# A change to a kernel

A Trainium2 kernel in raw Bass. Each change is traced through the code before it is run; then its result is given, and at the end why.

## The inputs

From the reference program:

~~~python
D_MODEL = 2048
BATCH = 1
SEQ = 256
DEPTH = 2
N_MIXERS = 2
N_LAYERS_A = (DEPTH + 1) // 2
N_LAYERS_B = DEPTH // 2
DSA_PATTERNS = ((128, 1), (512, 4), (2048, 16))
DSA_GROUPS = len(DSA_PATTERNS)
DSA_HEADS = 16
DSA_HEAD_DIM = 128
DSA_WIDTH = DSA_HEADS * DSA_HEAD_DIM
DSA_BLOCK = 128
DSA_IN = 3 * DSA_GROUPS * DSA_WIDTH + DSA_WIDTH
MLA_HEADS = 16
MLA_Q_RANK = 512
MLA_KV_RANK = 512
MLA_NOPE = 128
MLA_ROPE = 64
MLA_V = 128
MLA_WIDTH = MLA_HEADS * MLA_V
MLA_IN = MLA_Q_RANK + MLA_KV_RANK + MLA_ROPE + MLA_WIDTH
MLA_QBLOCK = 128
ROPE_THETA = 10000.0
RMS_EPS = 1e-6
LN_EPS = 1e-5
DEEPNORM_ALPHA = (2 * DEPTH) ** 0.25
DEEPNORM_BETA = (8 * DEPTH) ** -0.25
CHUNK = 64
EPS = 1e-6
NEG = -1e30
CONV_K = 4
HD_A = 128
W_A = D_MODEL // 2
H_A = W_A // HD_A
LOOKBACK = 8
BAND = (LOOKBACK + 1) * CHUNK
REL_MAX = 256
H_B = 4
W_B = D_MODEL // 2
HD_B = W_B // H_B
FORGET_BIAS = 3.0
W_C = D_MODEL // 2
N_BLK_C = 8
BLK_C = W_C // N_BLK_C
C_RG = 8.0
HD_D = 128
def setup_inputs(seed=0):
    out = dict(first_inputs(seed))
    for name, value in second_inputs(seed + 1).items():
        if name != "x":
            out[name + "_2"] = value
    return out
def setup_inputs(seed=0):
    import zlib
    import numpy as np
    out = dict(_drawn_inputs(seed))
    spreads = {}
    factors = {'mla_q_norm': 8.0,
     'mla_kv_norm': 8.0,
     'ev_qn_gain_2': 8.0,
     'ev_kn_gain_2': 8.0,
     'ev_rel_bias_2': 4.734,
     'od_conv_c_b_2': 4.293,
     'od_gate_b_2': 6.961,
     'od_onorm_2': 3.558}
    for name, (base, spread) in spreads.items():
        noise = np.random.default_rng([zlib.crc32(name.encode()), seed]).standard_normal(out[name].shape)
        drawn = base * np.exp(spread * noise) if base else spread * noise
        out[name] = jnp.asarray(drawn.astype(out[name].dtype))
    for name, factor in factors.items():
        out[name] = (out[name] * factor).astype(out[name].dtype)
    return out
~~~

## The kernel

This version passes the check below. Parts that the changes do not touch are left out, as marked.

~~~python
from contextlib import ExitStack, contextmanager
import math
import numpy as np
import concourse.bass as bass
import concourse.mybir as mybir
F32 = mybir.dt.float32
F32R = mybir.dt.float32r
I32 = mybir.dt.int32
ALU = mybir.AluOpType
ACT = mybir.ActivationFunctionType
AX = mybir.AxisListType
ds = bass.ds
P = 128
D = 2048
S = 256
TB = S // P
KT = D // P
N = 512
HALF = N // 2
# ... lines 20 to 39 left out
def index(i):
    return i if isinstance(i, Index) else Index(i)
class Program:
# ... lines 43 to 56 left out
    def track(self, name):
        t = Track(self, name)
        self.tracks.append(t)
        return t
    def put(self, eng, fn, *after, signal=None, inc=1, by_itself=None):
        self.items[eng].append(("op", list(flat(after)), fn, signal, inc, by_itself))
    def emit(self, name, eng):
        for t in self.tracks:
            t.close()
            for key, owner in t.owner.items():
                if t.repeats and owner == name:
                    eng.sem_inc(t.sem(key), t.per[key])
        self._emit(eng, self.items[name], {})
    def _emit(self, eng, items, seen):
        for it in items:
# ... lines 72 to 78 left out
            _, after, fn, sem, inc, by_itself = it
            looped = False
            waits = {}
            for t in after:
# ... lines 83 to 89 left out
                if key not in waits or waits[key][1].b < val.b:
                    waits[key] = (t.track.sem(sem_[1]), val)
            for key, (s, val) in waits.items():
# ... lines 93 to 95 left out
                eng.wait_ge(s, val.v)
# ... lines 97 to 100 left out
            if sem:
                r.then_inc(sem[0].sem(sem[1]), inc)
# ... lines 103 to 112 left out
        self.track, self.key, self.step, self.n = track, key, step, n
# ... lines 114 to 116 left out
        st = self.step
        return (self.track.name, key), Index(st.b * per + n, st.loop if st.a else None, st.a * per)
class Track:
# ... lines 120 to 123 left out
    def sem(self, key):
        return self.sems[key]
    def own(self, key, eng):
        if key not in self.sems:
            self.sems[key] = self.prog.ctx.enter_context(self.prog.nc.semaphore(f"{self.name}_{key}"))
# ... lines 129 to 140 left out
    def do(self, eng, fn, *after, sem=None, inc=1, name=None, by_itself=None):
        key = sem or eng
        self.own(key, eng)
        self.count[key] = self.count.get(key, 0) + inc
        tok = Tok(self, key, self.step, self.count[key])
        if name:
            self.names[name] = (key, self.count[key])
        self.prog.put(eng, fn, *after, signal=(self, key), inc=inc, by_itself=by_itself)
        return tok
    def at(self, step, name):
        return Tok(self, None, index(step), name)
def quiet(side):
    for _ in side:
        pass
def paced(side, n):
    for _ in side:
        for _ in range(n):
            yield
def build_program(nc, a, out, layers=(0, 1, 2, 3)):
    pe, act, dve, pool = nc.tensor, nc.scalar, nc.vector, nc.gpsimd
    ctx = ExitStack()
    with ctx:
        pr = Program(nc, ctx)
        def sb(name, shape, dt=F32):
            return ctx.enter_context(nc.sbuf_tensor(name, shape, dt))
        raw = sb("raw", [P, 4, 4, N])
        whi = sb("whi", [P, 4, 2, N], F32R)
        wlo = sb("wlo", [P, 4, 2, N], F32R)
        xh = sb("xh", [P, KT, S], F32R)
        xl = sb("xl", [P, KT, S], F32R)
        x = sb("x", [P, TB, D])
        y = sb("y", [P, TB, D])
        ident = sb("ident", [P, P])
        ones = sb("ones", [P, P])
        nhalf = sb("nhalf", [P, 64])
        small = sb("small", [P, 256])
# ... lines 177 to 180 left out
        vec = sb("vec", [P, 256])
        cosb = sb("cosb", [P, TB, 64])
        sinb = sb("sinb", [P, TB, 64])
        WORK = 19200
        work = sb("work", [P, WORK])
        ps = ctx.enter_context(nc.psum_tensor("ps", [P, 8, N], F32))
# ... lines 187 to 202 left out
        t_ident = c.do("pool", lambda: pool.affine_select(
# ... lines 204 to 224 left out
        def stream(units, side=None, step=None, last=False):
# ... lines 226 to 228 left out
            if not ring.started:
                for k in range(AHEAD):
                    split(index(step), k)
            step = index(step)
            ring.started = True
            ring.step = step
            t = None
            for j, (halves, n, mm, waits, done) in enumerate(units):
# ... lines 237 to 243 stand in the diff
                        split(step, k + AHEAD)
                    hi, lo = (v[:, :, 0:n] for v in slot(k))
                    for l in range(2):
# ... lines 247 to 249 left out
                        if l == 0 and side is not None:
# ... lines 251 to 266 left out
        IN_ORDER = tuple(range(KT // 2))
        def unit(w, cols, j, bank, waits, tx=None, done=None, pairs=IN_ORDER):
# ... lines 269 to 283 left out
            return (halves, n, lambda s, l, hi, lo: products(
                xh, xl, 4 * j + 2 * s + l, l, hi, lo, n, bank, j == 0 and s + l == 0, j == 3 and s + l == 2),
                [waits if j == 0 else [], tx[2 * j:2 * j + 2] if tx else []], done)
        def project(w, cols, bank, waits, side=None, step=None, last=False, tx=None, pairs=IN_ORDER):
            return stream([unit(w, cols, j, bank, waits, tx, None, pairs) for j in range(4)], side, step, last)
        def transposed(tr, src, nk, dh, dl, waits, gain=None, wait_bank=None, banks=(4, 5, 6, 7)):
            freed = [wait_bank] * len(banks)
            tok = []
            for g in range(nk // 2):
                b = banks[g % len(banks)]
                def tp(g=g, b=b):
                    for l in range(2):
                        for tb in range(TB):
                            m = pe.transpose(ps[:, b, (l * TB + tb) * P:(l * TB + tb + 1) * P],
                                             src(tb, 2 * g + l), ident[:, :])
                    return m
                t = tr.do("pe", tp, waits(g) if callable(waits) else waits if g == 0 else [],
                          freed[g % len(banks)], t_ident)
                if gain is None:
                    pv = ps[:, b, :].rearrange("p (l t) -> p l t", l=2)
                    hh, ll = dh[:, 2 * g:2 * g + 2, :], dl[:, 2 * g:2 * g + 2, :]
                    th = tr.do("act", lambda hh=hh, pv=pv: act.copy(hh, pv), t)
                    tl = tr.do("dve", lambda hh=hh, ll=ll, pv=pv: dve.tensor_tensor(
                        ll, pv, hh.bitcast(F32), ALU.subtract), t, th)
                else:
                    ops = []
                    for l in range(2):
                        k = 2 * g + l
                        ops.append((ps[:, b, l * S:(l + 1) * S], dh[:, k, :], dl[:, k, :], gain[:, k:k + 1]))
                    for pv, hh, _, gg in ops:
                        th = tr.do("act", lambda hh=hh, pv=pv, gg=gg: act.activation(
                            hh, pv, ACT.Copy, scale=gg), t)
                    for pv, hh, ll, gg in ops:
                        tl = tr.do("dve", lambda hh=hh, ll=ll, pv=pv, gg=gg: dve.scalar_tensor_tensor(
                            out=ll, in0=pv, scalar=gg, in1=hh.bitcast(F32), op0=ALU.mult,
                            op1=ALU.subtract), t, th)
                freed[g % len(banks)] = tl
                tok.append([th, tl])
            return tok
# ... lines 323 to 326 left out
        def root_inverse(tr, dst, src, k, eps, scale, waits):
            t = tr.do("dve", lambda: dve.tensor_scalar(dst, src, scale, eps, ALU.mult, ALU.add), waits)
# ... lines 329 to 335 left out
        def load(name, dst, src, *after, scattered=False):
            return pr.track("ld_" + name).do("pool", lambda: pool.dma_start(
                dst, src(), allow_slow_non_contiguous=scattered), *after,
# ... lines 339 to 345 stand in the diff
                ("gb", a["od_gate_b_2"][0].rearrange("(c p) -> c p", p=P), 16),
                ("lam", a["od_lambda_2"][0].rearrange("(c p) -> c p", p=P), 8),
                ("ev", a["ev_norm_2"][0].rearrange("(c p) -> c p", p=P), 16),
# ... lines 349 to 352 left out
        setup = pr.track("setup")
        vrows = y[:, 0, 0:2 * P].rearrange("p (g c) -> p g c", g=2)
        col, at, tl = {}, 0, []
        t_vz = setup.do("dve", lambda: dve.memset(vrows, 0.0))
        for name, src, n in rows:
            g = 0 if at < 96 else 1
            o = at if g == 0 else at - 96
            tl.append(setup.do("sp", lambda g=g, o=o, n=n, src=src: nc.sync.dma_start(
# ... lines 361 to 369 stand in the diff
            def __init__(self, tr, step, n):
                self.tr, self.step, self.n, self.tok = tr, index(step), n, {}
                tr.begin(step)
            def do(self, eng, stage, h, fn, *after, **kw):
                t = self.tr.do(eng, fn, *after, name=f"{stage}{h}", **kw)
                self.tok[stage, h] = t
                return t
# ... lines 377 to 380 left out
            def prior(self, name):
                return self.tr.at(self.step + -1, name)
        def attend(hd, h, scores, ready, parts, scale, nblk, tbank, pt, pv, fin, sc, gap=1):
            mx, nb, den, rden = (sc[:, 2 * i:2 * i + 2] for i in range(4))
            t = hd.do("pe", "sc", h, scores, ready, hd.before("mask", h), hd.before("pt", h))
            for tb, (s_, m_, w_) in enumerate(parts):
                t1 = hd.do("dve", "mask", h, lambda s_=s_, m_=m_, w_=w_, tb=tb: dve.tensor_tensor_reduce(
                    w_, s_, m_() if callable(m_) else m_, 1.0, LOWEST, ALU.add, ALU.max, mx[:, tb:tb + 1]),
                    t, hd.before("tp", h), hd.before("fin", h),
                    by_itself=lambda: dve.memset(small[:, 255:256], 0.0))
            t2 = hd.do("dve", "nb", h, lambda: dve.tensor_scalar(nb, mx, -scale, None, ALU.mult), t1)
# ... lines 392 to 409 left out
        def gates(name, w, c0, y0, nslab, waits, scratch, side=None, half=None, tx=None):
# ... lines 411 to 413 left out
            def two_slabs(i):
                tr.begin(i + 1)
                for s in range(2):
                    free = tr.at(i, f"g{s}")
                    tm = project(w, [((i * (2 * N)) + (c0 + s * N), N)], 2 * s, [waits, free],
# ... lines 419 to 428 left out
        def gate_out(tr, name, src, c, n, ready, scratch, scratch_free, half=None):
            if half is None:
                tr.do("act", lambda: act.activation(y[:, :, ds(c.v, n)], src, ACT.Copy, scale=0.5), ready)
                t = tr.do("act", lambda: act.activation(scratch, src, ACT.Tanh, scale=0.5), ready, scratch_free)
            else:
                for tb in range(TB):
                    tr.do("act", lambda tb=tb: act.activation(
                        y[:, tb, ds(c.v, n)], src[:, tb], ACT.Copy, scale=half[:, tb:tb + 1]), ready)
                for tb in range(TB):
                    t = tr.do("act", lambda tb=tb: act.activation(
                        scratch[:, tb], src[:, tb], ACT.Tanh, scale=half[:, tb:tb + 1]), ready, scratch_free)
            return tr.do("dve", lambda: dve.scalar_tensor_tensor(
                out=y[:, :, ds(c.v, n)], in0=scratch, scalar=1.0, in1=y[:, :, ds(c.v, n)],
                op0=ALU.add, op1=ALU.mult), t, name=name)
        def last_product(name, w, side, early, end, free, alpha, last, pairs=IN_ORDER):
# ... lines 444 to 476 left out
        def layer_norm(layer, ready, free):
# ... lines 478 to 486 left out
            tv = tr.do("pool", lambda: pool.tensor_tensor(rstd[:, :], rstd[:, :], nhalf[:, 0:TB], ALU.pow),
                       tv, t_const)
            tv = tr.do("dve", lambda: dve.scalar_tensor_tensor(
                out=hrstd[:, :], in0=mv[:, :, 0], scalar=-1.0, in1=rstd[:, :], op0=ALU.mult, op1=ALU.mult), tv, t)
            out_ = []
# ... lines 492 to 511 left out
        def scaled_out(tr, dst, src, *after, name=None):
            for tb in range(TB):
                t = tr.do("act", lambda tb=tb: act.activation(
                    dst(tb), src(tb), ACT.Copy, scale=rstd[:, tb:tb + 1]), *after, name=name)
            return t
        def rope_tables(cosa, sina, base):
            tr = pr.track("rope")
            FA, FB = 64, 32
            F = FA + FB
            c_ = Carve(base)
            inv, pos = c_(F), c_(TB)
            ang, kk, r, rc, m = (c_(TB, F) for _ in range(5))
# ... lines 524 to 529 stand in the diff
                    ang[:, tb], inv, pos[:, tb:tb + 1], None, ALU.mult), t, ti)
            two_pi = 2 * math.pi
            c1 = 6.28125
            c2 = float(np.float32(math.floor((two_pi - c1) * 2.0 ** 22) / 2.0 ** 22))
            c3 = two_pi - c1 - c2
            magic = 1.5 * 2.0 ** 23
            t = tr.do("dve", lambda: dve.tensor_scalar(kk, ang, 1 / two_pi, magic, ALU.mult, ALU.add), t)
            t = tr.do("dve", lambda: dve.tensor_scalar(kk, kk, magic, None, ALU.subtract), t)
            src = ang
            for cc in (c1, c2, c3):
# ... lines 540 to 549 left out
            for tb in range(TB):
                for half in range(2):
                    sg = -1.0 if half == 0 else 1.0
                    for hh in range(2):
# ... lines 554 to 556 left out
                        tr.do("act", lambda tb=tb, hh=hh, o=o, sg=sg: act.activation(
                            sina[:, 2 * tb + hh, o], r[:, tb, 0:FA], ACT.Sin, scale=sg), t)
                    o = slice(half * FB, half * FB + FB)
# ... lines 560 to 572 stand in the diff
            PAIRS = 8
            PACE0 = 2
            c_ = Carve()
            h = c_(10, TB, HALF)
            t1, t2 = c_(4, P), c_(4, P)
            qk = c_(6, 2, S)
            vb = c_(G, TB, HALF)
            zs = c_(TB, HALF)
            sm = c_(9 * P)
            pt = c_(9 * P)
# ... lines 583 to 588 stand in the diff
            m0 = mask[:, 0:G * P].rearrange("p (g k) -> p g k", g=G)
            m1 = mask[:, G * P:].rearrange("p (g k) -> p g k", g=G)
            tm = tr.do("pool", lambda: pool.memset(mask, 0.0))
            it = t2.rearrange("p a b -> p (a b)")[:, 0:S].bitcast(I32)
            for g, dil in ((1, 4), (2, 16)):
                t = tr.do("dve", lambda dil=dil: dve.tensor_scalar(it, iv, dil - 1, None, ALU.bitwise_and), t, tm)
                t = tr.do("dve", lambda g=g: dve.tensor_scalar(m0[:, g], it[:, 0:P], 1.0, NEG, ALU.min, ALU.mult), t, tm)
                t = tr.do("dve", lambda g=g: dve.tensor_scalar(m1[:, g], it, 1.0, NEG, ALU.min, ALU.mult), t, tm)
            for g in range(G):
                t = causal(tr, m0[:, g], P, 0, t)
                t = causal(tr, m1[:, g], S, P, t)
# ... lines 600 to 606 stand in the diff
            BLOCKS = [(0, 0), (0, 1), (0, 2), (1, 0), (1, 1), (1, 2), (2, 0), (2, 1), (2, 2), (3, 0)]
            ROT = [0, 1, 3, 4, 6, 7]
            def pair_projection(pair, side, base):
                ev.begin(pair + 1)
                for s in range(5):
                    cols = [(pair * HALF + (3 * g + t) * D, HALF) for g, t in BLOCKS[2 * s:2 * s + 2]]
                    b = 2 * (s % 2)
                    free = ev.at(pair + 1, f"out{s - 2}") if s >= 2 else \
                        ev.at(pair, "out4" if s == 0 else "out3")
                    tm = project(w, cols, b, [free], side, step=(pair * 5) + (base + s), tx=tx)
                    dst = h[:, 2 * s:2 * s + 2].rearrange("p b t c -> p t b c")
                    src = ps[:, b:b + 2, :].rearrange("p t (b c) -> p t b c", b=2)
                    took = [tr.at(pair, f"took{k}") for k in (2 * s, 2 * s + 1)]
                    if s < 4:
                        ev.do("act", lambda dst=dst, src=src: act.copy(dst, src), tm, took, name=f"out{s}")
                    else:
                        ev.do("act", lambda: act.copy(h[:, 8], ps[:, 0:2, 0:HALF]), tm, took)
                        ev.do("act", lambda: act.activation(h[:, 9], ps[:, 0:2, HALF:N], ACT.Copy, scale=0.5),
                              tm, took, name="out4")
            def pair_attention(pair):
# ... lines 627 to 632 left out
                tz = tr.do("dve", lambda: dve.scalar_tensor_tensor(
# ... lines 634 to 651 left out
                for n, blk in enumerate(ROT):
# ... lines 653 to 659 left out
                    last = [tr.do("dve", lambda xv=xv: dve.tensor_tensor(xv, t1, t2, ALU.add), ta, tb1, tb2)]
# ... lines 661 to 666 left out
                def head(hh):
# ... lines 668 to 692 left out
                    parts = [(flat4[:, 0:G * P], mask[:, 0:G * P], sm[:, 0:G * P]),
                             (flat4[:, N:N + G * S], mask[:, G * P:], sm[:, G * P:])]
                    return attend(hd, hh, scores, [pend, t_mask], parts, P ** -0.5, 9, flat4, pt, pv, fin,
                                  small[:, 16 + 8 * hh:24 + 8 * hh], gap=2)
                flat4 = ps[:, Q:Q + 4, :].rearrange("p b n -> p (b n)")
                for hh in range(2):
                    for k, _ in enumerate(head(hh)):
# ... lines 700 to 706 stand in the diff
                quiet(side)
            end = tr.at(PAIRS, "fin1")
            t = last_product("out0", a["dsa_w_out"][0], pair_attention(index(PAIRS - 1)), tr.at(PAIRS - 1, "fin1"), end,
# ... lines 710 to 715 left out
        def layer1(ready, last):
            NOPE, ROPE, R = P, 64, 512
            QH, KH = NOPE + ROPE, 2 * P
            QUADS, HQ = 4, 4
# ... lines 720 to 726 left out
            t1, t2 = c_(TB, HQ, ROPE), c_(TB, HQ, ROPE)
            kp = c_(TB, ROPE)
            sm, pt, mask = c_(3 * P), c_(3 * P), c_(3 * P)
            scratch = c_(TB, N)
# ... lines 731 to 735 left out
            tx = transposed(pr.track("xt1"), lambda tb, k: x[:, tb, k * P:(k + 1) * P], KT, xh, xl, lambda g: ready[g // 2])
            la = pr.track("lat")
            outs = []
            for s, (c0, n) in enumerate(((0, R), (2 * R, ROPE), (R, R))):
                b = 2 * (s % 2)
                tm = project(w, [(c0, n)], b, [outs[0] if s == 2 else None], tx=tx)
# ... lines 742 to 896 left out
        def layer2(ready, last):
            HA, W = 8, 1024
            HB, DB = 4, 256
# ... lines 900 to 945 left out
            def pair_projection(pair, side, base, between=None):
                ev.begin(pair + 1)
                tm = project(w, [(pair * HALF, HALF), (pair * HALF + W, HALF)], 0,
                             [ev.at(pair, "outq")], side, step=(pair * 2) + base, tx=tx)
                scaled_out(ev, lambda tb: hqk[:, :, tb], lambda tb: ps[:, tb, :].rearrange("p (b c) -> p b c", b=2),
                           tm, t_rms, tr.at(pair, "tookk"), name="outq")
                tm = project(w, [(pair * HALF + 2 * W, HALF), (pair * HALF + 3 * W, HALF)], 2,
                             [ev.at(pair, "outv"), ev.at(pair, "gate")], side, step=(pair * 2) + (base + 1), tx=tx)
                scaled_out(ev, lambda tb: hv[:, tb], lambda tb: ps[:, 2 + tb, 0:HALF],
                           tm, t_rms, tr.at(pair, "tookv"), name="outv")
                gate_out(ev, "gate", ps[:, 2:4, HALF:N], pair * HALF, HALF, tm,
                         scratch[:, :, 0:HALF], ev.at(pair, "gate"), hrstd)
# ... lines 958 to 1074 left out
            def head_mlstm(head):
# ... lines 1076 to 1127 left out
                tst = tr.do("dve", lambda: dve.tensor_tensor(sT, ps[:, Q + 1, 0:3 * P], wt, ALU.mult), t, te,
# ... lines 1129 to 1164 left out
        def layer3(ready, last):
            H, W = 8, 1024
# ... lines 1167 to 1190 left out
            cpd = c_(6, PAD + S)
            QT, KTt, VT = c_(2, S), c_(2, S), c_(2, S)
            E = c_(2, 3 * P)
            u = c_(2, TB, P)
            TRN = c_(2, 4 * P)
            AD = c_(4, P)
            M, Mt, Z, B = c_(4, P), c_(4, P), c_(4, P), c_(4, P)
# ... lines 1198 to 1200 left out
            tx = transposed(pr.track("xt3"), lambda tb, k: x[:, tb, k * P:(k + 1) * P], KT, xh, xl, lambda g: ready[g // 2],
# ... lines 1202 to 1223 left out
            t_cp = tr.do("pool", lambda: pool.memset(cp[:, :, 0:PAD], 0.0), ready)
            t_cpd = tr.do("pool", lambda: pool.memset(cpd[:, :, 0:PAD], 0.0), ready)
            t_sel = selector(tr, sel[0:H], H, ready)
            t_one = tr.do("pool", lambda: pool.memset(rone[0:H], 1.0), ready)
# ... lines 1228 to 1253 stand in the diff
                tr.begin(pair + 1)
                prior = lambda n: tr.at(index(pair), n)
                here = [ev.at(pair + 1, "out"), ev.at(pair + 1, "gate")]
                def f():
                    for n in range(2):
                        for tb in range(TB):
                            m = pe.transpose(ps[:, Q, (n * TB + tb) * P:(n * TB + tb + 1) * P],
                                             hx[:, tb, n * P:(n + 1) * P], ident[:, :])
                    return m
                t = tr.do("pe", f, here, prior("cp"), dl.at(pair, "fin1"), done3["t"], name="took")
                t = tr.do("act", lambda: act.copy(cp[:, :, PAD:], ps[:, Q, :].rearrange("p (n t) -> p n t", n=2)),
                          t, t_cp, prior("conv"), name="cp")
                yield
                hc = small[:, 80:80 + 16]
                o = col["cw"]
                cwv = vec[:, o:o + 32].rearrange("p (j c) -> p c j", c=8)
                bk = lambda: (index(pair) * 2).v
                tcs = [tr.do("dve", lambda: dve.tensor_copy(
                    hc[:, 0:8].rearrange("p (c j) -> p c j", c=2), cwv[:, ds(bk(), 2), :]), prior("conv"), ready),
                    tr.do("dve", lambda: dve.tensor_copy(hc[:, 8:10], vec[:, ds(bk() + col["cb"], 2)]), prior("conv"), ready),
                    tr.do("dve", lambda: dve.tensor_copy(hc[:, 10:12], hgb[:, ds(bk(), 2)]), prior("i1"), t_gb),
# ... lines 1275 to 1285 stand in the diff
                        for s in range(2):
                            m = pe.matmul(ps[:, bank, s * S:(s + 1) * S], gwc[:, n, s * P:(s + 1) * P], xc[:, n],
                                          start=True, stop=True)
                        return m
                    t = tr.do("pe", g, tconv, tgc, prior("i1"), name="gates")
                    t1 = tr.do("act", lambda n=n, bank=bank: act.activation(
                        gt[:, 0], ps[:, bank, 0:S], ACT.Tanh, scale=0.5, bias=hc[:, 10 + n:11 + n]), t,
                        gfree[0] if n else prior("tw"))
                    t2 = tr.do("act", lambda n=n, bank=bank: act.activation(
                        gt[:, 1], ps[:, bank, S:N], ACT.Tanh, scale=0.5, bias=hc[:, 12 + n:13 + n]), t,
# ... lines 1296 to 1332 left out
            def delta_gates():
# ... lines 1334 to 1338 left out
                te = tr.do("act", lambda: act.activation(alog, alog, ACT.Exp), t_al)
# ... lines 1340 to 1352 left out
            def delta_projection(pair, side, base):
                evd.begin(pair + 1)
                tm = project(w, [(pair * HALF + 2 * W, HALF), (pair * HALF + 3 * W, HALF)], 0,
# ... lines 1356 to 1358 left out
                tm = project(w, [(pair * HALF + 4 * W, HALF), (pair * HALF + 5 * W, HALF)], 2,
# ... lines 1360 to 1364 left out
            def delta_heads(pair):
# ... lines 1366 to 1369 left out
                hidx = lambda: (index(pair) * 2).v
                cps = []
                for n in range(3):
                    bank = Q + n % 2
                    def f(n=n, bank=bank):
                        for hh in range(2):
                            for tb in range(TB):
                                m = pe.transpose(ps[:, bank, (hh * TB + tb) * P:(hh * TB + tb + 1) * P],
                                                 hh4[:, n, tb, hh * P:(hh + 1) * P], ident[:, :])
                        return m
                    t = tr.do("pe", f, here, rg_.at(pair + 1, "end"), cps[0] if n == 2 else [prior("od1"), prior("qk1"), prior("lvl")],
# ... lines 1381 to 1393 stand in the diff
                tsel = tr.do("dve", lambda: dve.tensor_copy(selc[0:H], sel[0:H, ds(hidx(), 2), :]), t_sel, prior("R1"))
# ... lines 1395 to 1422 stand in the diff
                        for k in range(4):
                            r = pe.matmul(ps[:, Q, 4 * n + k:4 * n + k + 1], m_[:, k, :], ones[:, 0:1],
                                          start=True, stop=True)
                    return r
                t = tr.do("pe", ssq, ts_, cps)
                def vturn():
                    for hh in range(2):
                        for tb in range(TB):
                            m = pe.transpose(ps[:, Q + 1, (hh * TB + tb) * P:(hh * TB + tb + 1) * P],
                                             VT[:, hh, tb * P:(tb + 1) * P], ident[:, :])
                    return m
                tvt = tr.do("pe", vturn, outs_, cps, name="vt")
                sc = small[:, 144:176]
                t = tr.do("dve", lambda: dve.tensor_scalar(sc[:, 0:8], ps[:, Q, 0:8], EPS, None, ALU.add), t, prior("fin1"))
                t = tr.do("pool", lambda: pool.tensor_tensor(sc[:, 0:8], sc[:, 0:8], nhalf[:, 0:8], ALU.pow), t)
                yield
                bh = hc[:, 24:28].rearrange("p (t h) -> p h t", t=TB)
# ... lines 1440 to 1448 stand in the diff
                yield
                for hh in range(2):
                    t = tr.do("pe", lambda hh=hh: pe.matmul(ps[:, Q, 0:S], selc[0:H, hh, :], rdec[0:H],
                                                            start=True, stop=True),
                              tsel, done3["t"], tu, prior("lvl"), dfree[0] if hh else None, name=f"R{hh}")
                    td = tr.do("dve", lambda hh=hh: dve.tensor_tensor(
                        sc[:, 20:21], ps[:, Q, P - 1:P], dec(hh, 1), ALU.add), t, tcs, dfree[0] if hh else None)
                    e0 = E[:, hh]
                    te = tr.do("dve", lambda hh=hh, e0=e0: dve.scalar_tensor_tensor(
                        out=e0[:, 0:P], in0=ps[:, Q, 0:P], scalar=-1.0, in1=mincl,
                        op0=ALU.mult, op1=ALU.add), t, t_incl, outs_)
                    te = tr.do("dve", lambda hh=hh, e0=e0: dve.tensor_scalar(
                        e0[:, P:S], ps[:, Q, 0:P], -1.0, None, ALU.mult), t, outs_)
                    te = tr.do("dve", lambda hh=hh, e0=e0: dve.scalar_tensor_tensor(
# ... lines 1463 to 1498 left out
                tb0 = tr.do("pool", lambda: pool.tensor_tensor(B, AD, bc(lev[:, 0], 1, 4), ALU.mult), ta_, dfree[0],
                            t_lev, prior("lvl"))
                tm_ = tr.do("dve", lambda: dve.tensor_tensor(M, bc(ident[:, :], 1, 4), B, ALU.subtract), tb0, ts_, t)
                def mturn():
                    for n in range(4):
                        m = pe.transpose(ps[:, Q, n * P:(n + 1) * P], M[:, n, :], ident[:, :])
                    return m
                t = tr.do("pe", mturn, tm_, te)
# ... lines 1507 to 1513 stand in the diff
                        return m
                    tz = tr.do("pe", z, tb_, tmt)
                    tb0 = tz
                    tzc = tr.do("act", lambda: act.copy(four(Z), ps[:, Q, :]), tz)
                    yield
                    def dm(l=l):
                        for n in range(4):
                            m = pe.matmul(ps[:, Q + 1, n * P:(n + 1) * P], M[:, n, :], Z[:, n, :], start=True, stop=True)
# ... lines 1522 to 1528 left out
                    if l < 6:
                        tm_ = tr.do("dve", lambda: dve.tensor_tensor(four(M), four(M), ps[:, Q + 2, :], ALU.subtract), t)
# ... lines 1531 to 1587 left out
            delta_projection(index(0), side, base)
            blocks_projection(index(0), side, base)
            quiet(side)
            with pr.loop(1, HP) as i:
                side = recurrences(i + -1)
                delta_projection(i, side, base)
                blocks_projection(i, side, base)
                quiet(side)
            return last_product("out3", a["od_w_out_2"][0], recurrences(index(HP - 1)),
# ... lines 1597 to 1603 stand in the diff
        t = fin.do("sp", lambda: nc.sync.dma_start(out[0].rearrange("(t p) d -> p t d", p=P), x[:, :, :]),
                   t, sem="out", inc=16)
        fin.do("sp", lambda: nc.sync.nop(), t)
        block = ctx.enter_context(nc.Block())
        @block.tensor
        def _(eng):
            pr.emit("pe", eng)
        @block.scalar
        def _(eng):
            pr.emit("act", eng)
        @block.vector
        def _(eng):
            pr.emit("dve", eng)
        @block.gpsimd
        def _(eng):
            pr.emit("pool", eng)
        @block.sync
        def _(eng):
# ... lines 1622 to 1625 left out
def declare(nc, inputs, layers=(0, 1, 2, 3)):
# ... lines 1627 to 1640 left out
~~~

## The check

Each version is built for the chip and then run in the instruction-level simulator with its race detector on. The run must end, and the outputs must be finite and agree with the reference within bounds. A version can fail by a data race, a semaphore race, a deadlock, NaN or inf, wrong values, a read of memory that it has not written, or a refusal by the build. The simulator fills memory that was never written with NaN and refuses most reads of bytes that still belong to an earlier tile. The race detector takes semaphore waits and drains, with what follows from them, as order. Queue order serves between TensorE's matmuls and transposes, except in the row-tile case below; on another engine it does not order a compute instruction's write after an earlier compute instruction's read, whatever the distance. It also counts as data races, when nothing orders them, two engines on one PSUM bank and 32-partition quadrant, reads included; two matmuls from different row tiles of one tiling mode into one bank and quadrant; and two Pool instructions in which different Q7 cores both read or both write the same 16 partitions, the cores being counted from each operand's start partition. A wait on an engine's compute instruction covers its earlier compute instructions. Most reads of SBUF or PSUM bytes last written under another tensor's name are refused, padding included.

## Change 1, to the kernel above

~~~diff
--- before.py
+++ after.py
@@ -237,7 +237,7 @@
                 free = Tok(ring, "dve", step + -1, 2 * j + 2)
                 for dst, src in halves:
                     ring.do("sp", lambda dst=dst, src=src, j=j: nc.sync.dma_start(
-                        dst(raw[:, j]), src()), free, sem=f"raw{j}", inc=16, by_itself=nc.sync.nop)
+                        dst(raw[:, j]), src()), free, sem=f"raw{j}", inc=16)
                 for s in range(2):
                     k = 2 * j + s
                     if k + AHEAD < 8 or not last:
@@ -339,7 +339,10 @@
                                              sem="dma", inc=16)
         def row(v, n):
             return bass.AP(v.tensor, v.offset, [[0, P], [1, n]])
-        t_x = load("x", x[:, :, :], lambda: a["x"][0].rearrange("(t p) d -> p t d", p=P))
+        ldx = pr.track("ld_x")
+        t_x = [ldx.do("sp", lambda q=q: nc.sync.dma_start(
+            x[:, :, q * N:(q + 1) * N], a["x"][0].rearrange("(t p) d -> p t d", p=P)[:, :, q * N:(q + 1) * N]),
+            sem=f"q{q}", inc=16) for q in range(4)]
         rows = [("cd", a["od_conv_d_w_2"][0].rearrange("j (c p) -> (j c) p", p=P), 96),
                 ("cw", a["od_conv_c_w_2"][0].rearrange("j (c p) -> (j c) p", p=P), 32),
                 ("cb", a["od_conv_c_b_2"][0].rearrange("(c p) -> c p", p=P), 8),
@@ -361,9 +364,11 @@
                 vrows[o:o + n, g, :], src), t_vz, sem="vec", inc=16))
             col[name] = g * P + o
             at += n
-        t = setup.do("pe", lambda: [pe.transpose(ps[:, 7, g * P:(g + 1) * P], vrows[:, g, :], ident[:, :])
-                                    for g in range(2)][-1], tl[-1], t_ident)
-        t_vec = setup.do("dve", lambda: dve.tensor_copy(vec[:, :], ps[:, 7, 0:2 * P]), t)
+        t_vec, t_rope = [], []
+        def small_vectors():
+            t = setup.do("pe", lambda: [pe.transpose(ps[:, 7, g * P:(g + 1) * P], vrows[:, g, :], ident[:, :])
+                                        for g in range(2)][-1], tl[-1], t_ident)
+            t_vec.append(setup.do("dve", lambda: dve.tensor_copy(vec[:, :], ps[:, 7, 0:2 * P]), t))
         def vcol(name, n, k=0):
             return vec[:, col[name] + k:col[name] + k + n]
         class Heads:
@@ -524,6 +529,9 @@
             posi = small[:, 8:8 + TB].bitcast(I32)
             t = load("pos", posi, lambda: a["positions"][0].rearrange("(t p) -> p t", p=P), scattered=True)
             ti = load("inv", inv, lambda: row(a["inv_freq"], F))
+            for _ in range(6):
+                yield
+            small_vectors()
             t = tr.do("dve", lambda: dve.tensor_copy(pos, posi), t)
             for tb in range(TB):
                 t = tr.do("dve", lambda tb=tb: dve.tensor_scalar(
@@ -560,13 +568,14 @@
                     tr.do("act", lambda tb=tb, o=o: act.activation(cosb[:, tb, o], rc[:, tb, FA:F], ACT.Sin), t)
                     te = tr.do("act", lambda tb=tb, o=o, sg=sg: act.activation(
                         sinb[:, tb, o], r[:, tb, FA:F], ACT.Sin, scale=sg), t)
-            return te
+                yield
+            t_rope.append(te)
         def causal(tr, m, w, base, t, strict=False):
             return tr.do("pool", lambda: pool.affine_select(
                 out=m, in_=m, compare_op=ALU.is_gt if strict else ALU.is_ge, fill=NEG, base=base,
                 pattern=[[-1, w]], channel_multiplier=1), t)
         ROPE_AT = 14592 + 1152
-        t_rope = rope_tables(work[:, ROPE_AT:ROPE_AT + 512].rearrange("p (a b) -> p a b", a=4),
+        tables = rope_tables(work[:, ROPE_AT:ROPE_AT + 512].rearrange("p (a b) -> p a b", a=4),
                              work[:, ROPE_AT + 512:ROPE_AT + 1024].rearrange("p (a b) -> p a b", a=4), ROPE_AT + 1024)
         def layer0(ready, last):
             G = 3
@@ -583,6 +592,7 @@
             mask = c_(9 * P)
             c_.at = ROPE_AT
             cosa, sina = c_(4, P), c_(4, P)
+            tx = transposed(pr.track("xt0"), lambda tb, k: x[:, tb, k * P:(k + 1) * P], KT, xh, xl, lambda g: ready[g // 2])
             tr = pr.track("mask0")
             iv = t1.rearrange("p a b -> p (a b)")[:, 0:S].bitcast(I32)
             t = tr.do("pool", lambda: pool.iota(iv, [[-1, S]], base=S, channel_multiplier=1))
@@ -600,7 +610,6 @@
             t_mask = tr.do("pool", lambda: pool.affine_select(
                 out=m1[:, 0], in_=m1[:, 0], compare_op=ALU.is_ge, fill=NEG, base=0,
                 pattern=[[1, S]], channel_multiplier=-1), t)
-            tx = transposed(pr.track("xt0"), lambda tb, k: x[:, tb, k * P:(k + 1) * P], KT, xh, xl, lambda g: ready[g // 2])
             w = a["dsa_w_in"][0]
             ev = pr.track("ev0")
             tr = pr.track("att0")
@@ -700,7 +709,7 @@
                         yield
             base = nstep[0]
             nstep[0] += 5 * PAIRS
-            pair_projection(index(0), None, base)
+            pair_projection(index(0), tables, base)
             with pr.loop(1, PAIRS) as i:
                 side = paced(pair_attention(i + -1), PACE0)
                 pair_projection(i, side, base)
@@ -1228,26 +1237,33 @@
             t = ln_of_1_plus_exp(tr, sp, vcol("lam", H), tmp8, ready, -1.0)
             t_sp = tr.do("dve", lambda: dve.tensor_scalar(sp, sp, 4.0, None, ALU.mult), t)
             t_gb = tr.do("dve", lambda: dve.tensor_scalar(hgb, vcol("gb", 2 * H), 0.5, None, ALU.mult), ready)
-            def taps(tr, out_, src, wc, bias, after):
-                s0 = lambda j: src[:, PAD - 3 + j:PAD - 3 + j + S]
-                if bias is None:
-                    t = tr.do("dve", lambda: dve.tensor_scalar(out_, s0(0), wc(0), None, ALU.mult), after)
-                else:
-                    t = tr.do("dve", lambda: dve.tensor_scalar(out_, s0(0), wc(0), bias, ALU.mult, ALU.add), after)
-                for j in range(1, 4):
-                    t = tr.do("dve", lambda j=j: dve.scalar_tensor_tensor(
-                        out=out_, in0=s0(j), scalar=wc(j), in1=out_, op0=ALU.mult, op1=ALU.add), t)
+            def taps(tr, jobs, after, name):
+                t = [after] * len(jobs)
+                for j in range(4):
+                    for n, (out_, src, wc, bias) in enumerate(jobs):
+                        s0 = src[:, PAD - 3 + j:PAD - 3 + j + S]
+                        if j:
+                            f = lambda out_=out_, s0=s0, wc=wc, j=j: dve.scalar_tensor_tensor(
+                                out=out_, in0=s0, scalar=wc(j), in1=out_, op0=ALU.mult, op1=ALU.add)
+                        elif bias is None:
+                            f = lambda out_=out_, s0=s0, wc=wc: dve.tensor_scalar(out_, s0, wc(0), None, ALU.mult)
+                        else:
+                            f = lambda out_=out_, s0=s0, wc=wc, bias=bias: dve.tensor_scalar(
+                                out_, s0, wc(0), bias, ALU.mult, ALU.add)
+                        t[n] = tr.do("dve", f, t[n], name=name if j == 3 and n == len(jobs) - 1 else None)
+                    if j % 2:
+                        yield
                 return t
             ev, rg_ = pr.track("ev3"), pr.track("lru")
             evd, dl = pr.track("evd"), pr.track("delta")
             done3 = {}
             def blocks_projection(pair, side, base):
                 ev.begin(pair + 1)
-                tm = project(w, [(pair * HALF, HALF), (pair * HALF + W, HALF)], 0,
+                tm = project(w, [(pair * HALF + W, HALF), (pair * HALF, HALF)], 0,
                              [evd.at(pair + 1, "outq")], side, step=(pair * 3) + (base + 2), tx=tx)
-                scaled_out(ev, lambda tb: hx[:, tb], lambda tb: ps[:, tb, 0:HALF],
+                scaled_out(ev, lambda tb: hx[:, tb], lambda tb: ps[:, tb, HALF:N],
                            tm, t_rms, rg_.at(pair, "took"), name="out")
-                gate_out(ev, "gate", ps[:, 0:2, HALF:N], pair * HALF, HALF, tm, scratch,
+                gate_out(ev, "gate", ps[:, 0:2, 0:HALF], pair * HALF, HALF, tm, scratch,
                          evd.at(pair + 1, "gate"), hrstd)
             def blocks_lru(pair):
                 tr = rg_
@@ -1275,11 +1291,9 @@
                     tr.do("dve", lambda: dve.tensor_copy(hc[:, 12:14], hgb[:, ds(bk() + H, 2)]), prior("i1"), t_gb),
                     tr.do("dve", lambda: dve.tensor_copy(hc[:, 14:16], sp[:, ds(bk(), 2)]), prior("i1"), t_sp)]
                 tgc = tr.do("dve", lambda: dve.tensor_copy(gwc, gw[:, ds(bk(), 2), :]), t_gw, prior("gates"))
-                for n in range(2):
-                    t = taps(tr, xc[:, n], cp[:, n], lambda j, n=n: hc[:, 4 * n + j:4 * n + j + 1],
-                             hc[:, 8 + n:9 + n], [t, tcs, prior("gates"), prior("ix")])
-                tconv = tr.do("dve", lambda: dve.memset(small[:, 254:255], 0.0), t, name="conv")
-                yield
+                tconv = yield from taps(tr, [
+                    (xc[:, n], cp[:, n], lambda j, n=n: hc[:, 4 * n + j:4 * n + j + 1], hc[:, 8 + n:9 + n])
+                    for n in range(2)], [t, tcs, prior("gates"), prior("ix")], "conv")
                 for n in range(2):
                     bank = Q + 1 + n
                     def g(n=n, bank=bank):
@@ -1381,13 +1395,13 @@
                               name="took")
                     cps.append(tr.do("act", lambda n=n, bank=bank: act.copy(
                         cpd[:, 2 * n:2 * n + 2, PAD:], ps[:, bank, :].rearrange("p (h t) -> p h t", h=2)),
-                        t, t_cpd, prior("conv")))
+                        t, t_cpd, prior("convv" if n == 2 else "conv")))
                 yield
                 hc = small[:, 100:140]
                 cdv = vec[:, 0:96].rearrange("p (j c) -> p c j", c=24)
                 tcs = [tr.do("dve", lambda n=n: dve.tensor_copy(
                     hc[:, 8 * n:8 * n + 8].rearrange("p (c j) -> p c j", c=2),
-                    cdv[:, ds(hidx() + 8 * n, 2), :]), prior("conv"), ready) for n in range(3)]
+                    cdv[:, ds(hidx() + 8 * n, 2), :]), prior("conv"), prior("convv"), ready) for n in range(3)]
                 tcs += [tr.do("dve", lambda o=o, src=src: dve.tensor_copy(
                     hc[:, o:o + 4].rearrange("p (t c) -> p t c", t=TB), src[:, :, ds(hidx(), 2)]),
                     prior("fin1"), prior("E1"), done3["t"]) for o, src in ((24, beta), (28, dcol))]
@@ -1395,28 +1409,42 @@
                 bcol = lambda hh, tb: hc[:, 24 + 2 * tb + hh:25 + 2 * tb + hh]
                 dec = lambda hh, tb: hc[:, 28 + 2 * tb + hh:29 + 2 * tb + hh]
                 dsts = (QT, KTt, VT)
+                def jobs(n):
+                    return [(dsts[n][:, hh], cpd[:, 2 * n + hh],
+                             lambda j, c=2 * n + hh: hc[:, 4 * c + j:4 * c + j + 1], None) for hh in range(2)]
+                flatE, flatT = (v_.rearrange("p a b -> p (a b)") for v_ in (E, TRN))
+                scr = [flatE[:, 0:S], flatE[:, S:2 * S]] + [flatT[:, m * S:(m + 1) * S] for m in range(4)]
                 outs_ = []
-                for n in range(3):
+                def silus(n, after):
+                    t1 = [tr.do("act", lambda hh=hh: act.activation(
+                        scr[2 * n + hh], dsts[n][:, hh], ACT.Tanh, scale=0.5),
+                        after[hh], prior("st"), prior("uu"), prior("od1")) for hh in range(2)]
                     for hh in range(2):
-                        c = 2 * n + hh
-                        dst = dsts[n][:, hh]
-                        t = taps(tr, dst, cpd[:, c], lambda j, c=c: hc[:, 4 * c + j:4 * c + j + 1], None,
-                                 [cps, tcs, prior("kk1"), prior("qk1"), prior("vt")])
-                        if n == 2 and hh == 1:
-                            tr.do("dve", lambda: dve.memset(small[:, 253:254], 0.0), t, name="conv")
-                        s_ = E.rearrange("p a b -> p (a b)")[:, 0:S] if hh == 0 else \
-                            TRN.rearrange("p a b -> p (a b)")[:, 0:S]
-                        t1 = tr.do("act", lambda dst=dst, s_=s_: act.activation(s_, dst, ACT.Tanh, scale=0.5),
-                                   t, outs_[-2] if len(outs_) > 1 else [prior("st"), prior("uu"), prior("od1")])
-                        t2 = tr.do("dve", lambda dst=dst, s_=s_: dve.scalar_tensor_tensor(
-                            out=dst, in0=s_, scalar=1.0, in1=dst, op0=ALU.add, op1=ALU.mult), t1)
-                        outs_.append(tr.do("dve", lambda dst=dst: dve.tensor_scalar(
-                            dst, dst, 0.5, None, ALU.mult), t2))
+                        outs_.append(tr.do("dve", lambda hh=hh: dve.scalar_tensor_tensor(
+                            out=dsts[n][:, hh], in0=scr[2 * n + hh], scalar=1.0, in1=dsts[n][:, hh],
+                            op0=ALU.add, op1=ALU.mult), t1[hh]))
+                free = [prior("kk1"), prior("qk1"), prior("vt")]
+                temps = [v_.rearrange("p a b -> p (a b)")[:, m * S:(m + 1) * S] for v_ in (Z, B, AD) for m in range(2)]
+                ends = []
+                for hh, (dst, src, wc, _) in enumerate(jobs(2)):
+                    parts = [dst] + temps[3 * hh:3 * hh + 3]
+                    for j in range(4):
+                        tp = tr.do("act", lambda j=j, src=src, wc=wc, parts=parts: act.activation(
+                            parts[j], src[:, PAD - 3 + j:PAD - 3 + j + S], ACT.Copy, scale=wc(j)),
+                            cps, tcs, free, prior("fin1"), name="convv")
+                    for j in range(1, 4):
+                        tp = tr.do("pool", lambda j=j, parts=parts: pool.tensor_tensor(
+                            parts[0], parts[0], parts[j], ALU.add), tp)
+                    ends.append(tp)
+                for n in range(2):
+                    silus(n, (yield from taps(tr, jobs(n), [cps, tcs, free], "conv" if n else None)))
                     yield
+                silus(2, ends)
+                yield
                 for n in range(2):
                     ts_ = tr.do("act", lambda n=n: act.activation(
                         (M if n == 0 else Mt).rearrange("p a b -> p (a b)"),
-                        dsts[n].rearrange("p a b -> p (a b)"), ACT.Square), outs_, prior("lvl"), prior("uu"))
+                        dsts[n].rearrange("p a b -> p (a b)"), ACT.Square, scale=0.5), outs_, prior("lvl"), prior("uu"))
                 yield
                 def ssq():
                     for n, m_ in enumerate((M, Mt)):
@@ -1440,9 +1468,12 @@
                 rk = sc[:, 4:8].rearrange("p (h t) -> p h t", h=2)
                 rb_ = sc[:, 8:12].rearrange("p (h t) -> p h t", h=2)
                 c2 = sc[:, 12:16].rearrange("p (h t) -> p h t", h=2)
-                t1 = tr.do("dve", lambda: dve.tensor_tensor(rb_, rk, bh, ALU.mult), t, tcs)
-                t2 = tr.do("dve", lambda: dve.tensor_tensor(c2, rk, rb_, ALU.mult), t1)
-                rq = tr.do("dve", lambda: dve.tensor_scalar(sc[:, 16:20], sc[:, 0:4], P ** -0.5, None, ALU.mult), t)
+                t1 = tr.do("dve", lambda: dve.scalar_tensor_tensor(
+                    out=rb_, in0=rk, scalar=0.5, in1=bh, op0=ALU.mult, op1=ALU.mult), t, tcs)
+                t2 = tr.do("dve", lambda: dve.scalar_tensor_tensor(
+                    out=c2, in0=rk, scalar=0.5, in1=rb_, op0=ALU.mult, op1=ALU.mult), t1)
+                rq = tr.do("dve", lambda: dve.tensor_scalar(
+                    sc[:, 16:20], sc[:, 0:4], 0.25 * P ** -0.5, None, ALU.mult), t)
                 tu = tr.do("dve", lambda: dve.tensor_tensor(
                     u.rearrange("p h t d -> p (h t) d"), ps[:, Q + 1, :].rearrange("p (k d) -> p k d", k=4),
                     bc(sc[:, 8:12], 2, P), ALU.mult), t1, tvt, prior("od1"), prior("uu"))
@@ -1507,7 +1538,7 @@
                 tmt = tr.do("act", lambda: act.copy(four(Mt), ps[:, Q, :]), t)
                 for l in range(1, 7):
                     tb_ = tr.do("pool", lambda l=l: pool.tensor_tensor(B, AD, bc(lev[:, l], 1, 4), ALU.mult),
-                                tb0, tm_)
+                                tb0, tm_ if l == 1 else None)
                     def z():
                         for n in range(4):
                             m = pe.matmul(ps[:, Q, n * P:(n + 1) * P], B[:, n, :], Mt[:, n, :], start=True, stop=True)
@@ -1597,7 +1628,10 @@
                                 [dl.at(HP - 1, "fin1"), rg_.at(HP - 1, "end")], [dl.at(HP, "fin1"), rg_.at(HP, "end")],
                                 [evd.at(HP, "outq"), evd.at(HP, "outv"), evd.at(HP, "gate"), ev.at(HP, "gate"), done3["read"]],
                                 1.0, last, pairs=(0, 1, 2, 4, 5, 6, 3, 7))
-        t = [[t_x, t_vec, t_rope]] * 4
+        t = t_x
+        if layers[0] != 0:
+            quiet(tables)
+            t = [[t_x, t_vec, t_rope]] * 4
         for n in layers:
             t = {0: layer0, 1: layer1, 2: layer2, 3: layer3}[n](t, n == layers[-1])
         fin = pr.track("store")
~~~

### Trace

1. Hunks in order.
 - Ring loads lose `by_itself=nc.sync.nop`.
 - `x` loads as four column quarters on SP, semaphores `q0` to `q3`.
 - The `vec` transposes (PSUM bank 7) move into `small_vectors()`.
 - `rope_tables` becomes a generator, run as side work of pair 0's first projections.
 - Layer 0's `transposed` moves ahead of the mask code.
 - Layer 3 `taps` becomes a generator over several jobs.
 - `blocks_projection` swaps its column halves.
 - "conv" now names the last tap, and "convv" is new.
 - The v convolution goes to ACT and Pool, with temporaries in `Z`, `B`, `AD`.
 - Silu loses its 0.5 factor and uses six scratch slices in `E` and `TRN`; scale constants follow.
 - Pool's `B` multiply waits on `tm_` only at `l == 1`.
 - The start tokens become `t_x`.

2. Ring loads. `eng.wait_ge(s, val.v)` is emitted separately, and the `free` token and `inc=16` stay. What `by_itself` adds is in lines 97-100, which are left out. On the printed lines no wait or increment goes away.

3. Quarter loads. Quarter q holds columns 512q to 512q+511, so k tiles 4q to 4q+3. `transposed` reads tiles 2g and 2g+1 and waits `ready[g // 2]`: g=0,1 use q0, g=3 reads tiles 6,7 in q1, g=7 reads 14,15 in q3. Each quarter has its own semaphore, so the Trainium skill's warning on DMA engines about two DMAs in flight filling one count does not bite here. The row loads share "vec", but the wait is on the last token, the full total.

4. Does the side generator finish, and when? It yields six times, then once per tb: eight yields. A project has 4 units times 2 slots, with the side advanced twice in each slot, after the `l == 0` product and at the slot's end: sixteen advances. Advance 1 issues the pos and inv loads; advance 6 stops at the sixth yield; advance 7 (j=1, s=1) runs `small_vectors()`, the DVE chain and tb=0; advance 8 does tb=1; advance 9, at j=2, s=0, appends `te`. Five projects offer 80 advances, so nothing is dropped.

5. Bank 7. `transposed` uses banks 4 to 7, and g=7 lands in bank 7, read by ACT (`act.copy`) and DVE (subtract). The moved transposes write `ps[:, 7, ...]` and wait only on `tl[-1], t_ident`. Can PE overwrite or collide with those readers? The side runs at j=1, s=1, after lines 247-249, where the product of that slot belongs. Unit 3 waits `tx[6:8]`, that is `[th, tl]` of g=6 and g=7. PE passes those waits only after the transposes, but by then it has waited for DVE splits of the ring, which are queued behind the subtract of g=7, and that subtract waited on ACT's copy. The count of six yields places the transposes at j=1, s=1. The body of lines 247-249 is not printed; with the product ahead of the side, the bank is free.

6. Afterwards DVE copies bank 7 into `vec`. Attention of pair 0 next uses banks Q to Q+3. Before that, PE has waited for later DVE splits of the ring, and a wait on an engine's compute instruction covers its earlier compute instructions. A cycle? The DVE copy waits on PE transposes; PE ahead of them needs splits already queued on DVE. No cycle.

7. Who orders the Sin writes (ACT) before the first reads of `cosa` and `sina`? All Sin instructions are queued at advances 7 and 8, before `out0`. The rotation reads `h`, which ACT's `out` copies write, so a wait on any of those covers Sin. Space: layer 0 carves 5120+1024+3072+1536+512+3*1152 = 14720 words, below `ROPE_AT` = 15744; the tables end at 16768, where the rope scratch (1058 words) begins. No overlap. `vrows` in `y` is read by PE before any layer 0 gate writes `y`.

8. `taps`. Each job chains its own token through `t[n]`; lambdas bind `out_`, `s0`, `wc`, `j`. For two jobs the name lands on j=3, n=1, the last DVE instruction, so "conv" covers both. `tconv` is a list of both tokens. Removing the memsets removes only a name carrier.

9. `blocks_projection`. Columns `pair*HALF` now sit in `HALF:N`, from which `hx` is taken; `+W` sits in `0:HALF`, from which the gate is taken. Consistent.

10. v convolution. hh=0 uses VT0, Z0, Z1, B0; hh=1 uses VT1, B1, AD0, AD1: disjoint. ACT writes four scaled slices, Pool adds three times, each waiting on the previous `tp`. All are SBUF operands, legal for Pool. Old readers of `VT` are covered by `prior("vt")`; old readers of `Z`, `B`, `AD` by `prior("fin1")`, which follows the level loop. Later `B` is rewritten by Pool after `ta_`; that follows `outs_`, since `te` waits `outs_` and the v silu waits `ends`. `cpd` rows 4,5 and the `hc` taps wait on `prior("convv")`.

11. Scratch. Slices are E 0:256, 256:512 and TRN in four quarters, sized 768 and 1024. They now reach head 1's halves. Earlier readers are guarded by `st`, `uu`, `od1`; new writers of `E` wait `outs_`, all six entries. The lines naming `st` and `od1` are left out.

12. Values. q, k and v are doubled. Square uses `scale=0.5`, so norms are unchanged. `rb_` = 0.5·rk·β suits 2v; `c2` = 0.25·rk²·β suits 4·k·k; `rq` has 0.25 for 4·q·k. All three agree.

13. Pool `B` at l≥2. The old wait on `tm_` also carried order to PE through `tb_`. `B` itself is safe: `tb0 = tz` has PE finished reading it, and the initial DVE read of `B` is kept for l=1. `dm` reads `M`, which DVE rewrites as `tm_`; is `tm_` waited on there? The wait list of `dm` lies in lines 1522-1528, left out. An open risk, not a shown fault.

14. Start tokens. With layer 0 first, `t_x` has four entries. `vec` is read in later layers, whose `ready` follows much later DVE work, covering the copy.

15. Weighing: no printed line shows a failure. The riskiest new access is bank 7's late transposes, closed by PE's earlier waits for DVE splits of the ring. Next is `dm` reading `M`, a possible data race if its hidden waits omit `tm_`. A pass is the forecast.

Verdict before the run: it passes the check (chance of passing: 73 in 100).

### Result

The version passed the check.

## Why change 1 passed

A near version was refused by the build:

~~~text
ValueError: I-13603: Engine Pool is invalid for TensorScalarPtr instruction. Must be DVE. A scalar_tensor_tensor runs only on the Vector engine (DVE), and the compiler refuses the program. Use nc.vector.scalar_tensor_tensor
  line 69, in emit: self._emit(eng, self.items[name], {})
  line 76, in _emit: self._emit(eng, inner, {})
  line 100, in _emit: r = fn()
  line 1238, in <lambda>: f = lambda out_=out_, s0=s0, wc=wc, j=j: e.scalar_tensor_tensor(
~~~

From that version to this one (the hunks that bear on the fault; 11 others are left out):

~~~diff
--- before.py
+++ after.py
@@ -1229,6 +1238,5 @@
             t_sp = tr.do("dve", lambda: dve.tensor_scalar(sp, sp, 4.0, None, ALU.mult), t)
             t_gb = tr.do("dve", lambda: dve.tensor_scalar(hgb, vcol("gb", 2 * H), 0.5, None, ALU.mult), ready)
-            def taps(tr, eng, jobs, after, name):
-                e = {"dve": dve, "pool": pool}[eng]
+            def taps(tr, jobs, after, name):
                 t = [after] * len(jobs)
                 for j in range(4):
@@ -1236,12 +1244,12 @@
                         s0 = src[:, PAD - 3 + j:PAD - 3 + j + S]
                         if j:
-                            f = lambda out_=out_, s0=s0, wc=wc, j=j: e.scalar_tensor_tensor(
+                            f = lambda out_=out_, s0=s0, wc=wc, j=j: dve.scalar_tensor_tensor(
                                 out=out_, in0=s0, scalar=wc(j), in1=out_, op0=ALU.mult, op1=ALU.add)
                         elif bias is None:
-                            f = lambda out_=out_, s0=s0, wc=wc: e.tensor_scalar(out_, s0, wc(0), None, ALU.mult)
+                            f = lambda out_=out_, s0=s0, wc=wc: dve.tensor_scalar(out_, s0, wc(0), None, ALU.mult)
                         else:
-                            f = lambda out_=out_, s0=s0, wc=wc, bias=bias: e.tensor_scalar(
+                            f = lambda out_=out_, s0=s0, wc=wc, bias=bias: dve.tensor_scalar(
                                 out_, s0, wc(0), bias, ALU.mult, ALU.add)
-                        t[n] = tr.do(eng, f, t[n], name=name if j == 3 and n == len(jobs) - 1 else None)
+                        t[n] = tr.do("dve", f, t[n], name=name if j == 3 and n == len(jobs) - 1 else None)
                     if j % 2:
                         yield
@@ -1418,13 +1425,20 @@
                             op0=ALU.add, op1=ALU.mult), t1[hh]))
                 free = [prior("kk1"), prior("qk1"), prior("vt")]
-                vt_ = taps(tr, "pool", jobs(2), [cps, tcs, free], "convv")
+                temps = [v_.rearrange("p a b -> p (a b)")[:, m * S:(m + 1) * S] for v_ in (Z, B, AD) for m in range(2)]
                 ends = []
-                def run_pool():
-                    ends.extend((yield from vt_))
-                quiet(run_pool())
+                for hh, (dst, src, wc, _) in enumerate(jobs(2)):
+                    parts = [dst] + temps[3 * hh:3 * hh + 3]
+                    for j in range(4):
+                        tp = tr.do("act", lambda j=j, src=src, wc=wc, parts=parts: act.activation(
+                            parts[j], src[:, PAD - 3 + j:PAD - 3 + j + S], ACT.Copy, scale=wc(j)),
+                            cps, tcs, free, prior("fin1"), name="convv")
+                    for j in range(1, 4):
+                        tp = tr.do("pool", lambda j=j, parts=parts: pool.tensor_tensor(
+                            parts[0], parts[0], parts[j], ALU.add), tp)
+                    ends.append(tp)
                 for n in range(2):
-                    silus(n, "dve", (yield from taps(tr, "dve", jobs(n), [cps, tcs, free], "conv" if n else None)))
+                    silus(n, (yield from taps(tr, jobs(n), [cps, tcs, free], "conv" if n else None)))
                     yield
-                silus(2, "pool", ends)
+                silus(2, ends)
                 yield
                 for n in range(2):
~~~

The change moves the v convolution of `delta_heads` off DVE, and its easiest break was the choice of Pool instruction.

The near version ran it as `taps(tr, "pool", jobs(2), [cps, tcs, free], "convv")`. For `j` of 1 to 3 that called `e.scalar_tensor_tensor` with `e` equal to `pool`. The build refused it: "Engine Pool is invalid for TensorScalarPtr instruction. Must be DVE". That rule comes from the message, which names this lambda.

The passing version fixes `taps` to `dve`. It splits each v tap with `j` of 1 to 3 in two (tap 0 needs only the scale): an ACT `act.activation(..., ACT.Copy, scale=wc(j))` makes the scaled slice, and `pool.tensor_tensor(parts[0], parts[0], parts[j], ALU.add)` adds it. The kernel already uses `pool.tensor_tensor`, and all its operands here are in SBUF, so the GpSimd bar on PSUM is not touched.

The split needs three temporaries per head. They are disjoint halves of `Z`, `B` and `AD`, guarded by `prior("fin1")`; each add waits on `tp`, and `silus(2, ends)` waits on the last add.

The other delicate place is bank 7. Six yields put `small_vectors()` in unit 1 (j=1, s=1), where PE has already waited for DVE splits of the ring, queued behind the subtract of g=7, which itself waited on ACT's copy of that bank. No run shows that place broken.

On a chip. No chip run of this version is shown, and a pass in the simulator leaves that open.

The trace in hindsight. Step 10 decided most: it walks the ACT slices, the Pool adds, the disjoint temporaries and their waits. It judges legality by operand memory alone and does not ask which instruction Pool accepts, the point on which the near version fell. Steps 4 and 5 take up bank 7. Recounted: eight yields, sixteen advances per project, 14720 words below 15744, scratch of 768 and 1024 words.

Steps 2, 5, 11 and 13 met left-out lines: what `by_itself` adds, where the product stands beside the side work, the names `st` and `od1`, and the waits of `dm`. The pass settles for the checker that dropping `tm_` for `l` above 1 leaves no reported race; which wait covers `M` is not printed.

To carry over. When DVE work is moved to Pool, check each instruction for its engine as well as its operands: here `scalar_tensor_tensor` became an ACT scale and a Pool `tensor_tensor` add, with temporaries that need their own waits.
